# A change to a kernel

A Trainium2 kernel in Tile. Each change is traced through the code before it is run; then its result is given, and at the end why.

## The inputs

From the reference program:

~~~python
D_MODEL = 1024
BATCH = 1
SEQ = 2048
DEPTH = 1
RWKV_HEAD = 64
RWKV_HEADS = 8
RWKV_DIM = RWKV_HEADS * RWKV_HEAD
W_LORA = 64
A_LORA = 64
G_LORA = 128
DECAY_SCALE = math.exp(-0.5)
LNX_EPS = 64e-5
ATT_HEADS = 8
ATT_KV_HEADS = 2
ATT_HEAD = 64
ATT_DIM = ATT_HEADS * ATT_HEAD
KV_DIM = ATT_KV_HEADS * ATT_HEAD
WINDOW = 128
BLOCK = 128
NEG_INF = -1e30
N_EXPERTS = 16
CAPACITY_FACTOR = 2
EXPERT_FF = 1024
NORM_EPS = 1e-6
RWKV_SPLITS = (RWKV_DIM, 2 * RWKV_DIM, 3 * RWKV_DIM, 3 * RWKV_DIM + G_LORA,
               3 * RWKV_DIM + G_LORA + W_LORA, 3 * RWKV_DIM + G_LORA + 2 * W_LORA,
               3 * RWKV_DIM + G_LORA + 2 * W_LORA + A_LORA)
RWKV_COLS = 3 * RWKV_DIM + G_LORA + 2 * W_LORA + 2 * A_LORA
ATT_SPLITS = (ATT_DIM, ATT_DIM + KV_DIM, ATT_DIM + 2 * KV_DIM, ATT_DIM + 2 * KV_DIM + D_MODEL)
IN_COLS = RWKV_COLS + ATT_DIM + 2 * KV_DIM + 2 * D_MODEL
kernel_name = 'hybrid_rwkv7_swa_ec_moe'
~~~

The reference program's inputs, by name, type and shape:

~~~text
x: float32 [1, 2048, 1024]
norm_mix_g: float32 [1, 1024]
w_in: float32 [1, 1024, 4736]
mu_prev: float32 [1, 1920]
mu_next: float32 [1, 1920]
w0_f: float32 [1, 512]
w_up_f: float32 [1, 64, 512]
w0_b: float32 [1, 512]
w_up_b: float32 [1, 64, 512]
a0_f: float32 [1, 512]
a_up_f: float32 [1, 64, 512]
a0_b: float32 [1, 512]
a_up_b: float32 [1, 64, 512]
g_up: float32 [1, 128, 512]
k_k: float32 [1, 512]
k_a: float32 [1, 512]
r_k: float32 [1, 8, 64]
ln_x_w: float32 [1, 512]
ln_x_b: float32 [1, 512]
attn_sink: float32 [1, 8]
w_proj_rwkv: float32 [1, 512, 1024]
w_proj_attn: float32 [1, 512, 1024]
w_out: float32 [1, 1024, 1024]
norm_ffn_g: float32 [1, 1024]
w_router: float32 [1, 1024, 16]
exp_w_gate: float32 [1, 16, 1024, 1024]
exp_w_up: float32 [1, 16, 1024, 1024]
exp_w_down: float32 [1, 16, 1024, 1024]
norm_final_g: float32 [1024]
~~~

## The kernel

This version passes the check below. Parts that the changes do not touch are left out, as marked.

~~~python
import math
from contextlib import ExitStack
import numpy as np
import concourse.bass as bass
import concourse.tile as tile
from concourse import mybir
F32 = mybir.dt.float32
F32R = mybir.dt.float32r
BF16 = mybir.dt.bfloat16
I32 = mybir.dt.int32
AF = mybir.ActivationFunctionType
ALU = mybir.AluOpType
AX = mybir.AxisListType
PSUM = bass.MemoryType.PSUM
T = 2048
D = 1024
KD = D // 128
NQ = 4
QT = T // NQ
NBLK = T // 128
HEADS = 8
NPAIR = 4
C = 32
NSTEP = T // C
DECAY = math.exp(-0.5)
EPS = 1e-6
LN_EPS = 64e-5
NEXP = 16
FF = 1024
CAP = 2 * T // NEXP
VEC = {}
# ... lines 32 to 36 left out
NVEC = _o
class K:
    pass
def w_load(k, src):
    nc = k.nc
    raw = k.wpool.tile([128, KD, 128], F32, name="wraw")
    nc.sync.dma_start(raw, src)
    w = k.wpool.tile([128, 2, KD, 128], F32R, name="w")
    split(nc, w[:, 0], w[:, 1], raw, nc.gpsimd)
    return w
def gemm(k, w, hs):
    nc = k.nc
    ps = k.ps_mm.tile([128, 512], F32, name="mm")
    for i in range(KD):
        nc.tensor.matmul(ps, lhsT=w[:, 0, i], rhs=hs[i][:, 0], start=(i == 0), stop=False)
        nc.tensor.matmul(ps, lhsT=w[:, 0, i], rhs=hs[i][:, 1], start=False, stop=False)
        nc.tensor.matmul(ps, lhsT=w[:, 1, i], rhs=hs[i][:, 0], start=False, stop=(i == KD - 1))
    return ps
def mm3(nc, out, w, x, start=True, stop=True):
    nc.tensor.matmul(out, lhsT=w[0], rhs=x[0], start=start, stop=False)
    nc.tensor.matmul(out, lhsT=w[0], rhs=x[1], start=False, stop=False)
    nc.tensor.matmul(out, lhsT=w[1], rhs=x[0], start=False, stop=stop)
def split(nc, hi, lo, x, eng=None):
    nc.scalar.activation(hi, x, AF.Copy)
    (eng or nc.vector).tensor_sub(lo, x, hi)
def rsqrt(k, pool, y, x):
    nc = k.nc
    yi = y.bitcast(I32)
    nc.vector.tensor_scalar(yi, x.bitcast(I32), 1, None, op0=ALU.logical_shift_right)
    nc.vector.tensor_scalar(yi, yi, -1.0, 1597463007.0, op0=ALU.mult, op1=ALU.add)
    h = pool.tile(list(x.shape), F32, name="rsq_h")
    t = pool.tile(list(x.shape), F32, name="rsq_t")
    nc.vector.tensor_scalar(h, x, -0.5, None, op0=ALU.mult)
    for _ in range(3):
        nc.vector.tensor_mul(t, y, y)
        nc.vector.tensor_mul(t, t, h)
        nc.vector.scalar_tensor_tensor(out=y, in0=t, scalar=1.5, in1=y, op0=ALU.add, op1=ALU.mult)
def h_block(k, b, pool, stats=False):
    nc = k.nc
    hs = []
    acc = None
    for i in range(KD):
        x = k.xpool.tile([128, 512], F32, name="xi", bufs=4 if stats else 2)
        nc.sync.dma_start(x, k.I["xT"][:, i, b * 512:(b + 1) * 512])
        h = pool.tile([128, 2, 512], F32R, name="h")
# ... lines 82 to 85 left out
        if stats:
            sq = k.xpool.tile([128, 512], F32, name="sq", bufs=2)
# ... lines 88 to 93 left out
            else:
                t = k.xpool.tile([128, 512], F32, name="acc", bufs=2)
                nc.vector.tensor_add(t, acc, sq)
                acc = t
    if stats:
        ps = k.ps_mm.tile([128, 4], F32, name="mm")
        for j in range(4):
            nc.tensor.matmul(ps[:, j:j + 1], lhsT=acc[:, j * 128:(j + 1) * 128], rhs=k.ones_d, start=True, stop=True)
        ms = k.xpool.tile([128, 4], F32, name="ms")
        nc.vector.tensor_scalar(ms, ps, EPS, None, op0=ALU.add)
        rs = k.xpool.tile([128, 4], F32, name="rs")
        rsqrt(k, k.xpool, rs, ms)
        pb = k.ps_mm.tile([128, 512], F32, name="mm")
# ... lines 107 to 112 left out
def rwkv_in(k, hblk):
    nc = k.nc
    for ch in range(15):
        w = w_load(k, k.I["w_in"][ch])
        u = k.upool.tile([128, T + 2], F32, name="u")
# ... lines 118 to 122 left out
        s = k.upool.tile([128, T], F32, name="us")
# ... lines 124 to 129 left out
def lora_q(k, q):
    nc = k.nc
    sl = slice(q * QT, (q + 1) * QT)
    res = []
    for i in range(3):
        raw = k.prep.tile([128, QT], F32, name="t0")
        nc.sync.dma_start(raw, k.us[i][:, sl])
        if i == 0:
            nc.scalar.activation(raw, raw, AF.Tanh, scale=0.5)
            nc.vector.tensor_scalar(raw, raw, 0.5, 0.5, op0=ALU.mult, op1=ALU.add)
        elif i == 1:
            nc.scalar.activation(raw, raw, AF.Tanh)
        t = k.prep.tile([128, 2, QT], F32R, name=f"lora{i}")
        split(nc, t[:, 0], t[:, 1], raw, nc.gpsimd)
        res.append(t)
    ps = k.ps_l.tile([128, 4, NPAIR, 2], F32, name="pl")
    for p in range(NPAIR):
        sq = k.prep.tile([128, QT], F32, name="t0")
        nc.sync.dma_start(sq, k.us[3 + 3 * p][:, sl])
        nc.scalar.activation(sq, sq, AF.Square, scale=k.v("k_k", p))
        for j in range(4):
            nc.tensor.matmul(ps[:, j, p], lhsT=sq[:, j * 128:(j + 1) * 128], rhs=k.bones2, start=True, stop=True)
    ss = k.prep.tile([128, 32], F32, name="ss")
    nc.vector.tensor_scalar(ss, ps.rearrange("p j q e -> p (j q e)"), 1e-24, None, op0=ALU.max)
    rn = k.prep.tile([128, 32], F32, name="rn", bufs=2)
    rsqrt(k, k.prep, rn, ss)
    return res, rn.rearrange("p (j q e) -> p j q e", j=4, e=2)
def prep_pair(k, q, p, lora):
    nc = k.nc
    sl = slice(q * QT, (q + 1) * QT)
    pc = slice(p * 128, (p + 1) * 128)
    NC = QT // C
    lora, rn = lora
    kt = k.prep.tile([128, QT], F32, name="kt", bufs=2)
    nc.sync.dma_start(kt, k.us[3 + 3 * p][:, sl])
    rt = k.prep.tile([128, QT], F32, name="rt", bufs=2)
    vt = k.prep.tile([128, QT], F32, name="vt", bufs=2)
    nc.sync.dma_start(rt, k.us[4 + 3 * p][:, sl])
    nc.sync.dma_start(vt, k.us[5 + 3 * p][:, sl])
    pv = k.ps_t.tile([128, 4, 128], F32, name="pt")
    for j in range(4):
        nc.tensor.transpose(pv[:, j], vt[:, j * 128:(j + 1) * 128], k.ident)
    vtok = k.prep.tile([128, 4, 128], F32, name="t0")
# ... lines 173 to 176 left out
    rx = k.prep.tile([128, 4, 2, 64], F32, name="rx")
    nc.vector.tensor_copy(rx, rn[:, :, p, :, None].to_broadcast([128, 4, 2, 64]))
    rb = k.ps_l.tile([128, QT], F32, name="pl")
# ... lines 180 to 182 left out
    kk = k.prep.tile([128, QT], F32, name="kk")
    nc.vector.scalar_tensor_tensor(out=kk, in0=kt, scalar=k.v("k_k", p), in1=rb, op0=ALU.mult, op1=ALU.mult)
    def cv(t):
        return t.rearrange("p (c t) -> p c t", t=C)
    kds = []
    for d in range(2):
        rows = slice(d * 64, (d + 1) * 64)
        pw = k.ps_l.tile([128, QT], F32, name="pl")
        mm3(nc, pw, [k.wup[rows, s, pc] for s in range(2)], [lora[1][rows, s] for s in range(2)])
        th = k.prep.tile([128, QT], F32, name="th", bufs=2)
        nc.scalar.activation(th, pw, AF.Tanh, bias=k.v("w0h", d * 4 + p), scale=0.5)
        nc.vector.tensor_scalar(th, th, 1.0, None, op0=ALU.add)
        cs = k.prep.tile([128, QT], F32, name="cs", bufs=2)
# ... lines 196 to 199 left out
        G = k.prep.tile([128, QT], F32, name="G", bufs=2)
        nc.scalar.activation(G, cs, AF.Exp, scale=-0.5 * DECAY)
        Gi = k.prep.tile([128, QT], F32, name="Gi", bufs=2)
        nc.scalar.activation(Gi, cs, AF.Exp, scale=0.5 * DECAY)
        pa = k.ps_l.tile([128, QT], F32, name="pl")
        mm3(nc, pa, [k.aup[rows, s, pc] for s in range(2)], [lora[2][rows, s] for s in range(2)])
        ta = k.prep.tile([128, QT], F32, name="ta", bufs=2)
        nc.scalar.activation(ta, pa, AF.Tanh, bias=k.v("a0h", d * 4 + p), scale=0.5)
        kd = k.prep.tile([128, QT], F32, name=f"kd{d}")
# ... lines 209 to 213 left out
        KB = k.prep.tile([128, NC, 2, C], F32, name="KB", bufs=2)
        PR = k.prep.tile([128, NC, 2, C], F32, name="PR", bufs=2)
# ... lines 216 to 219 left out
        if d == 0:
            nc.gpsimd.tensor_mul(PR[:, :, 0, 1:], cv(kk)[:, :, 1:], cv(G)[:, :, :C - 1])
            nc.gpsimd.tensor_copy(PR[:, :, 0, 0:1], cv(kk)[:, :, 0:1])
            nc.gpsimd.tensor_copy(k.gc[:, 0, p, q * NC:(q + 1) * NC], cv(G)[:, :, C - 1])
        else:
            nc.gpsimd.tensor_mul(PR[:, :, 0, :C - 1], cv(kk)[:, :, :C - 1], cv(G)[:, :, 1:])
            nc.gpsimd.tensor_copy(PR[:, :, 0, C - 1:], cv(kk)[:, :, C - 1:])
            lo = T // C - (q + 1) * NC
            nc.gpsimd.tensor_copy(k.gc[:, 1, p, lo:lo + NC][:, ::-1], cv(G)[:, :, 0])
        pra = k.pra[d][q]
        for e in range(2):
            nc.sync.dma_start(pra[e * 64:e * 64 + 64, :, p, e],
                              PR[e * 64:e * 64 + 64].rearrange("p (m c) x t -> p m (c x t)", c=2))
        A = k.prep.tile([128, NC, 64], F32, name="A", bufs=2)
        L = k.prep.tile([128, NC, C], F32, name="L", bufs=2)
        for half in range(2):
            pA = k.ps_t.tile([128, 8, 64], F32, name="pt")
            for j in range(8):
                for e in range(2):
                    er = slice(e * 64, (e + 1) * 64)
                    nc.tensor.matmul(pA[64 - e * 64:128 - e * 64, j], lhsT=KB[er, half * 8 + j],
                                     rhs=PR[er, half * 8 + j], start=True, stop=True)
            nc.vector.tensor_mul(A[:, half * 8:half * 8 + 8], pA, k.amask[:, d, o, None, :].to_broadcast([128, 8, 64]))
            nc.scalar.activation(L[:, half * 8:half * 8 + 8], pA[:, :, 0:C], AF.Copy)
        for e in range(2):
            r0 = 64 - e * 64
            nc.sync.dma_start(pra[r0:r0 + 64, :, p, e], A[r0:r0 + 64].rearrange("p (m c) t -> p m (c t)", c=2))
            r0 = (3 - 2 * e - o) * 32
            nc.gpsimd.dma_start(k.lt[d][q][p, e].rearrange("u s t -> s u t"), L[r0:r0 + 32])
        KBh = k.prep.tile([128, NC, 2 * C], F32, name="KBh", bufs=2)
        nc.gpsimd.tensor_mul(KBh, KB.rearrange("p c x t -> p c (x t)"),
                             cv(G)[:, :, (C - 1 if d == 0 else 0), None].to_broadcast([128, NC, 2 * C]))
        KT = k.prep.tile([128, 2, 8, 64], F32, name="KT", bufs=2)
        for half in range(2):
            pT = k.ps_t.tile([128, 4, 2, 64], F32, name="pt")
            for j in range(4):
                c = half * 8 + 2 * j
                nc.tensor.transpose(pT[:, j].rearrange("p e j -> p (e j)"),
                                    KBh[:, c:c + 2].rearrange("p c x -> p (c x)"), k.ident)
            nc.scalar.activation(KT[:, :, half * 4:half * 4 + 4].rearrange("p e c j -> p c e j"), pT, AF.Copy)
        for e in range(2):
            for H in range(2):
                nc.sync.dma_start(k.kt[d][q][64 - e * 64:128 - e * 64, p, H], KT[H * 64:H * 64 + 64, e])
    bg = k.prep.tile([128, 2, QT], F32, name="bg")
    nc.gpsimd.tensor_add(kds[0], kds[0], kds[1])
    nc.vector.scalar_tensor_tensor(out=kds[1], in0=rt, scalar=k.v("r_k", p), in1=kds[0], op0=ALU.mult, op1=ALU.mult)
    pb = k.ps_l.tile([128, QT], F32, name="pl")
    nc.tensor.matmul(pb, lhsT=k.bones, rhs=kds[1], start=True, stop=True)
    nc.vector.tensor_mul(bg[:, 0], pb, vt)
    nc.scalar.activation(bg[:, 0], bg[:, 0], AF.Identity, bias=k.v("ln_b", p))
    pg = k.ps_l.tile([128, QT], F32, name="pl")
    mm3(nc, pg, [k.gup[:, s, pc] for s in range(2)], [lora[0][:, s] for s in range(2)])
    nc.scalar.activation(bg[:, 1], pg, AF.Copy)
    nc.sync.dma_start(k.bg[q][:, p], bg)
def invert(k, q, d):
    nc = k.nc
    N = k.inv.tile([128, C, C], F32, name="N")
    nc.sync.dma_start(N, k.lt[d][q].rearrange("p h u s t -> (p h u) s t"))
    X = k.inv.tile([128, C, C], F32, name="X")
    tmp = k.inv.tile([128, C, C], F32, name="tmp")
    nc.gpsimd.memset(X, 0.0)
    nc.gpsimd.memset(X.rearrange("p s t -> p (s t)")[:, 0:C * C:C + 1], 1.0)
    for i in range(1, C):
        if d == 0:
            t, r = i, slice(0, i)
        else:
            t, r = C - 1 - i, slice(C - i, C)
        col = N[:, r, t]
        nc.vector.tensor_mul(tmp[:, :i, :i], X[:, r, r], col[:, None, :].to_broadcast([128, i, i]))
        nc.vector.tensor_reduce(out=X[:, r, t], in_=tmp[:, :i, :i], op=ALU.add, axis=AX.X)
    nc.sync.dma_start(k.xt[d][q].rearrange("p h u s t -> (p h u) s t"), X)
def qkv(k, hblk):
    nc = k.nc
    for j in range(6):
        w = w_load(k, k.I["w_in"][15 + j])
        for b in range(NQ):
            ps = gemm(k, w, hblk[b])
            ev = k.evac.tile([128, 512], F32, name="ev")
            if j < 4:
                nc.vector.scalar_tensor_tensor(out=ev, in0=ps, scalar=0.125, in1=k.rstd[:, b],
                                               op0=ALU.mult, op1=ALU.mult)
                nc.sync.dma_start(k.qt[b][:, j], ev)
                continue
            nc.vector.tensor_mul(ev, ps, k.rstd[:, b])
            if j == 4:
                nc.sync.dma_start(k.kT[:, b * 512:(b + 1) * 512], ev)
            else:
                pv = k.ps_t.tile([128, 4, 128], F32, name="pt")
                for i in range(4):
                    nc.tensor.transpose(pv[:, i], ev[:, i * 128:(i + 1) * 128], k.ident)
                ev2 = k.evac.tile([128, 4, 128], F32, name="ev")
                nc.vector.tensor_copy(ev2, pv)
                nc.sync.dma_start(k.va[b * 512:(b + 1) * 512].rearrange("(j t) c -> t j c", t=128), ev2)
class Gates:
    def __init__(self, k, pool, h0):
        self.k, self.pool, self.h = k, pool, h0
        self.b = 0
        self.todo = [(b, j) for b in range(NQ) for j in range(16)]
        self.w = []
        self.i = 0
    def load(self):
        n = len(self.w)
        if n < len(self.todo):
            self.w.append(w_load(self.k, self.k.I["w_in"][21 + self.todo[n][1]]))
    def run(self, n, after=None):
        k, nc = self.k, self.k.nc
        with ExitStack() as es:
            if after is not None:
                es.enter_context(k.tc.issue_after(after))
            while n and self.todo:
                b, j = self.todo[0]
                if self.i == 0:
                    if j == 0:
                        self.rs = k.evac.tile([128, 512], F32, name="rs")
                        nc.sync.dma_start(self.rs, k.rsd[:, b])
                        if b:
                            self.h = h_block(k, b, self.pool)
                    while len(self.w) < 2 and len(self.w) < len(self.todo):
                        self.load()
                    self.ps = k.ps_mm.tile([128, 512], F32, name="mm")
                i, t = divmod(self.i, 3)
                w, h = self.w[0], self.h[i]
                nc.tensor.matmul(self.ps, lhsT=w[:, t // 2, i], rhs=h[:, t % 2], start=(self.i == 0),
                                 stop=(self.i == 3 * KD - 1))
                n -= 1
                self.i += 1
                if self.i == 3 * KD:
                    self.i = 0
                    self.todo.pop(0)
                    self.w.pop(0)
                    ev = k.evac.tile([128, 512], F32, name="ev")
                    nc.vector.tensor_mul(ev, self.ps, self.rs)
                    nc.scalar.activation(ev, ev, AF.Tanh, scale=0.5)
                    nc.scalar.dma_start(k.gl[b][:, j], ev)
def mixers(k):
    nc, tc = k.nc, k.tc
    with ExitStack() as es:
        hA = es.enter_context(tc.tile_pool(name="hA", bufs=8))
        k.wpool = es.enter_context(tc.tile_pool(name="wpool", bufs=2))
        with ExitStack() as e1:
            rp = e1.enter_context(tc.tile_pool(name="rstd_p", bufs=1))
            k.rstd = rp.tile([128, NQ, 512], F32, name="rstd")
            k.ps_mm = e1.enter_context(tc.tile_pool(name="ps_mm", bufs=4, space=PSUM))
            k.ps_t = e1.enter_context(tc.tile_pool(name="ps_t1", bufs=2, space=PSUM))
            hB = e1.enter_context(tc.tile_pool(name="hB", bufs=24))
            k.upool = e1.enter_context(tc.tile_pool(name="upool", bufs=1))
            hblk = []
            with tc.tile_pool(name="xpool", bufs=1) as k.xpool:
                for b in range(NQ):
                    hblk.append(h_block(k, b, hB if b else hA, True))
            rwkv_in(k, hblk)
            k.evac = e1.enter_context(tc.tile_pool(name="evac1", bufs=3))
# ... lines 372 to 374 left out
        k.evac = es.enter_context(tc.tile_pool(name="evac", bufs=2))
        k.xpool = es.enter_context(tc.tile_pool(name="xpool2", bufs=1))
        k.ps_mm = es.enter_context(tc.tile_pool(name="ps_mm2", bufs=1, space=PSUM))
        gates = Gates(k, hA, hblk[0])
        with tc.tile_pool(name="inv", bufs=1, side="right") as k.inv:
            stage1(k, gates)
        if k.stop == "stage1":
            return
        stage2(k, gates)
def stage1(k, gates):
    nc, tc = k.nc, k.tc
    with ExitStack() as es:
        k.ps_l = es.enter_context(tc.tile_pool(name="ps_l", bufs=4, space=PSUM))
        k.ps_t = es.enter_context(tc.tile_pool(name="ps_t", bufs=3, space=PSUM))
        k.prep = es.enter_context(tc.tile_pool(name="prep", bufs=1))
        c = es.enter_context(tc.tile_pool(name="lora_w", bufs=1))
        k.smask = c.tile([128, QT + 1], F32, name="smask")
        nc.sync.dma_start(k.smask, k.I["smask"])
        k.amask = c.tile([128, 2, 2, 64], F32, name="amask")
        nc.sync.dma_start(k.amask, k.I["amask"])
        for n in ("wup", "aup", "gup"):
            t = k.prep.tile([128, 512], F32, name="t0")
            nc.sync.dma_start(t, k.I[n])
            hl = c.tile([128, 2, 512], F32R, name=n)
            split(nc, hl[:, 0], hl[:, 1], t)
            setattr(k, n, hl)
        for q in (0, 3, 1, 2):
            lora = lora_q(k, q)
            for p in range(NPAIR):
                prep_pair(k, q, p, lora)
                gates.run(48)
            for d in range(2):
                invert(k, q, d)
class Chain:
    BUFS = 2
    def __init__(self, k, d):
        self.k, self.d = k, d
        self.tiles = {}
        self.units = [(g, e, o) for g in range(2) for e in range(2) for o in range(2)]
        self.W = [k.chl.tile([128, 2, 2, 2, 2, 64], F32, name=f"W{d}{i}", bufs=1) for i in range(self.BUFS)]
        for W in self.W:
            k.nc.gpsimd.memset(W, 0.0)
    def load(self, m):
        if m >= NSTEP // 2:
            return
        k, d, nc = self.k, self.d, self.k.nc
        mm = m if d == 0 else NSTEP // 2 - 1 - m
        q, mq = divmod(mm, 8)
        if m % 4 == 0:
            self.X = k.chx.tile([128, 2, 8, C], F32, name="X")
            cs = slice(mq // 4 * 8, mq // 4 * 8 + 8)
            for e in range(2):
                for o in range(2):
                    r = (3 - 2 * e - o) * 32
                    for g in range(2):
                        nc.sync.dma_start(self.X[r:r + 32, g], k.xt[d][q][2 * g + o, e, cs].rearrange("c s t -> s c t"))
        PRA = k.chl.tile([128, NPAIR, 2, 2, 2, C], F32, name=f"PRA{d}")
        nc.sync.dma_start(PRA.rearrange("p a e c x t -> p (a e c x t)"), k.pra[d][q][:, mq].rearrange("p a e x -> p (a e x)"))
        if m % 2 == 0:
            self.KT = k.chl.tile([128, NPAIR, 2, 2, 64], F32, name=f"KT{d}")
            b2 = 2 * (mq // 2)
            nc.sync.dma_start(self.KT.rearrange("p a h c t -> p (a h) (c t)"),
                              k.kt[d][q][:, :, :, b2:b2 + 2].rearrange("p a h c t -> p (a h) (c t)"))
        W = self.W[m % self.BUFS]
        src = k.vtok[q][mq * 64:mq * 64 + 64].rearrange("(c s) e o g i -> s c e o (g i)", s=C)
        for e in range(2):
            for o in range(2):
                r = (2 - 2 * e + o) * 32
                nc.sync.dma_start(W[r:r + 32, :, o, e].rearrange("p c g i -> p c (g i)"), src[:, :, e, o])
        self.tiles[m] = (PRA, self.KT, W, self.X)
    def step(self, s, y):
        k, d, nc = self.k, self.d, self.k.nc
        c = s if d == 0 else NSTEP - 1 - s
        c8, ci, cj = c % 8, c % 4, c % 2
        PRA, KT, W, X = self.tiles[s // 2]
        W = W[:, cj]
        ps = k.ps_c.tile([128, 512], F32, name=f"ps{d}")
        units = self.units
        def qd(x):
            return slice(x * 32, x * 32 + 32)
        def er(e):
            return slice(e * 64, e * 64 + 64)
        with k.tc.high_priority(offset=k.chain_lead):
            for g, e, o in units:
                u = 3 - 2 * e - o
                mm = nc.tensor.matmul(ps[qd(u), g * 64:g * 64 + 64], lhsT=PRA[:, 2 * g + o, e, cj, 0],
                                      rhs=W[:, o, e, g], start=True, stop=True, tile_position=(0, u * 32))
            self.mark = mm.ins
            ur = k.st.tile([128, 128], F32, name=f"ur{d}")
            nc.scalar.activation(ur, ps[:, 0:128], AF.Copy)
            for g, e, o in units:
                u = 3 - 2 * e - o
                nc.tensor.matmul(ps[qd(u), 128 + g * 64:192 + g * 64], lhsT=X[qd(u), g, c8],
                                 rhs=ur[qd(u), g * 64:g * 64 + 64], start=True, stop=True, tile_position=(u * 32, u * 32))
            for e in range(2):
                for o in range(2):
                    u = 3 - 2 * e - o
                    nc.scalar.activation(W[qd(u), o, e].rearrange("p g i -> p (g i)"), ps[qd(u), 128:256], AF.Copy)
            if s + 1 < NSTEP:
                Wn = self.W[(s + 1) // 2 % self.BUFS][:, 1 - cj]
                gcb = k.gc[:, d, :, s].rearrange("p (g o) -> p o g", o=2)
                SG = k.st.tile([128, 2, 2, 64], F32, name=f"SG{d}")
                for e in range(2):
                    nc.gpsimd.tensor_mul(SG[er(e)], W[er(e), :, e], gcb[er(e), :, :, None].to_broadcast([64, 2, 2, 64]))
                for g, e, o in units:
                    f0 = 256 + (o * 2 + g) * 64
                    nc.tensor.matmul(ps[er(e), f0:f0 + 64], lhsT=KT[er(1 - e), 2 * g + o, ci % 2, ci // 2],
                                     rhs=W[er(1 - e), o, e, g], start=True, stop=True,
                                     tile_position=(64 - e * 64, e * 64))
                for e in range(2):
                    nc.vector.tensor_add(Wn[er(e), :, e],
                                         ps[er(e), 256:].rearrange("p (o g i) -> p o g i", o=2, g=2), SG[er(e)])
        for g, e, o in units:
            nc.tensor.matmul(y[qd(ci), 2 * g + o, e], lhsT=PRA[:, 2 * g + o, e, cj, 1], rhs=W[:, o, e, g],
                             start=True, stop=True, tile_position=(0, ci * 32))
def finish_rwkv(k, b, y):
    nc = k.nc
    q, bq = divmod(b, 4)
    bg = k.ln.tile([128, NPAIR, 2, 128], F32, name="bgl")
    nc.sync.dma_start(bg, k.bg[q][:, :, :, bq * 128:(bq + 1) * 128])
    y3 = y.rearrange("p (h i) -> p h i", h=8)
    m = k.ln.tile([128, 8], F32, name="m")
# ... lines 497 to 499 left out
    sq = k.ln.tile([128, 8, 64], F32, name="sq")
    nc.scalar.activation(sq, y3, AF.Square)
    v = k.ln.tile([128, 8], F32, name="v")
    nc.vector.tensor_reduce(out=v, in_=sq, op=ALU.add, axis=AX.X)
    nc.vector.tensor_scalar(v, v, 1.0 / 64, LN_EPS, op0=ALU.mult, op1=ALU.add)
    r = k.ln.tile([128, 8], F32, name="r")
    rsqrt(k, k.ln, r, v)
    nc.vector.tensor_mul(y3, y3, r[:, :, None].to_broadcast([128, 8, 64]))
    pt = k.ps_a.tile([128, 4, 128], F32, name="pa")
    for p in range(NPAIR):
        nc.tensor.transpose(pt[:, p], y[:, p * 128:(p + 1) * 128], k.ident)
    yt = k.ln.tile([128, NPAIR, 128], F32, name="yt")
# ... lines 512 to 516 left out
def attention(k, b):
# ... lines 518 to 521 left out
    W = nk * 128
    off = (lo - (b - 1)) * 128
    qr = k.att.tile([128, 4, 128], F32, name="qr")
    nc.sync.dma_start(qr, k.qt[q][:, :, bq * 128:(bq + 1) * 128])
    kr = k.att.tile([128, 384], F32, name="kr")
    nc.sync.dma_start(kr[:, :W], k.kT[:, lo * 128:hi * 128])
    vs = k.att.tile([128, 3, 128], F32, name="vs")
    nc.sync.dma_start(vs[:, :nk], k.va[lo * 128:hi * 128].rearrange("(b t) c -> t b c", t=128))
    qs = k.att.tile([128, 2, 4, 128], F32R, name="qs")
    split(nc, qs[:, 0], qs[:, 1], qr, nc.gpsimd)
    ks = k.att.tile([128, 2, 384], F32R, name="ks")
    split(nc, ks[:, 0, :W], ks[:, 1, :W], kr[:, :W], nc.gpsimd)
    den = k.att.tile([128, 8], F32, name="den")
    av = k.ps_a.tile([128, 8, 64], F32, name="pa")
    for kv in range(2):
        rows = slice(kv * 64, kv * 64 + 64)
        mx = k.att.tile([128, 4], F32, name="mx")
        sc = []
        for i in range(4):
            ps = k.ps_a.tile([128, 384], F32, name="pa")
            mm3(nc, ps[:, :W], [qs[rows, s, i] for s in range(2)], [ks[rows, s, :W] for s in range(2)])
            t = k.att.tile([128, 384], F32, name="sc", bufs=8)
            nc.vector.tensor_tensor_reduce(out=t[:, :W], in0=ps[:, :W], in1=k.abias[:, kv * 4 + i, off:off + W],
                                           scale=1.0, scalar=-3e38, op0=ALU.add, op1=ALU.max,
                                           accum_out=mx[:, i:i + 1])
            sc.append(t)
        sk = k.vr("sink")[:, kv * 4:kv * 4 + 4]
        nm = k.att.tile([128, 4], F32, name="nm")
        nc.vector.tensor_max(nm, mx, sk)
        nc.vector.tensor_scalar(nm, nm, -1.0, None, op0=ALU.mult)
        es = k.att.tile([128, 4], F32, name="es")
# ... lines 553 to 555 left out
        for i in range(4):
            nc.scalar.activation(sc[i][:, :W], sc[i][:, :W], AF.Exp, bias=nm[:, i:i + 1], accum_out=d4[:, i:i + 1])
        nc.vector.tensor_add(d4, d4, es)
        for c in range(nk):
            pt = k.ps_a.tile([128, 4, 128], F32, name="pa")
            for i in range(4):
                nc.tensor.transpose(pt[:, i], sc[i][:, c * 128:(c + 1) * 128], k.ident)
            pT = k.att.tile([128, 4, 128], F32, name="pT", bufs=4)
            nc.vector.tensor_copy(pT, pt)
            for i in range(4):
                nc.tensor.matmul(av[:, 2 * i + kv], lhsT=pT[:, i], rhs=vs[:, c, rows],
                                 start=(kv == 0 and c == 0 and i == 0), stop=(c == nk - 1), skip_group_check=True)
    nc.vector.reciprocal(den, den)
    yq = k.att.tile([128, 8, 64], F32, name="yq")
    nc.vector.tensor_mul(yq, av, den[:, :, None].to_broadcast([128, 8, 64]))
    yp = k.ps_a.tile([128, 4, 128], F32, name="pa")
    for i in range(4):
        nc.tensor.transpose(yp[:, i], yq[:, 2 * i:2 * i + 2].rearrange("p v d -> p (v d)"), k.ident)
    ya = k.att.tile([128, 4, 128], F32, name="yat")
    nc.scalar.activation(ya, yp, AF.Copy)
    nc.scalar.dma_start(k.ya[q][:, :, bq * 128:(bq + 1) * 128], ya)
def stage2(k, gates):
    nc, tc = k.nc, k.tc
    k.chain_lead = 1200
    with ExitStack() as es:
        k.st = es.enter_context(tc.tile_pool(name="st", bufs=2))
        k.chx = es.enter_context(tc.tile_pool(name="chx", bufs=4))
        k.chl = es.enter_context(tc.tile_pool(name="chl", bufs=Chain.BUFS))
        k.ln = es.enter_context(tc.tile_pool(name="ln", bufs=1))
        k.att = es.enter_context(tc.tile_pool(name="att", bufs=1, side="right"))
        yp = es.enter_context(tc.tile_pool(name="yp", bufs=4))
        k.ps_c = es.enter_context(tc.tile_pool(name="ps_c", bufs=1, space=PSUM))
        k.ps_y = es.enter_context(tc.tile_pool(name="ps_y", bufs=1, space=PSUM))
        k.ps_a = es.enter_context(tc.tile_pool(name="ps_a", bufs=3, space=PSUM))
        cst = es.enter_context(tc.tile_pool(name="c2", bufs=1, side="right"))
        k.abias = cst.tile([128, 8, 384], F32, name="abias")
        nc.sync.dma_start(k.abias, k.I["abias"])
        ch = [Chain(k, d) for d in range(2)]
        for d in range(2):
            with tc.high_priority(offset=k.chain_lead):
                ch[d].load(0)
        for i in range(NBLK):
            y = [k.ps_y.tile([128, NPAIR, 2, 64], F32, name=f"y{d}") for d in range(2)]
            old = []
            for d in range(2):
                b = i if d == 0 else NBLK - 1 - i
                if i >= NBLK // 2:
                    old.append(yp.tile([128, 512], F32, name="yold"))
                    nc.sync.dma_start(old[d], k.ypart[b])
            for j in range(4):
                for d in range(2):
                    if j % 2 == 0:
                        with tc.high_priority(offset=k.chain_lead):
                            ch[d].load(2 * i + j // 2 + 1)
                    ch[d].step(4 * i + j, y[d])
                    gates.run(6, after=ch[d].mark)
            for d in range(2):
                b = i if d == 0 else NBLK - 1 - i
                src = y[d].rearrange("p a e i -> p (a e i)")
                acc = yp.tile([128, 512], F32, name="yacc", bufs=3)
                if i < NBLK // 2:
                    with tc.high_priority(offset=k.chain_lead):
                        nc.scalar.activation(acc, src, AF.Copy)
                    nc.scalar.dma_start(k.ypart[b], acc)
                else:
                    with tc.high_priority(offset=k.chain_lead):
                        nc.vector.tensor_add(acc, src, old[d])
                    with tc.high_priority(offset=500):
                        finish_rwkv(k, b, acc)
            attention(k, i)
def stage3(k):
    nc, tc = k.nc, k.tc
    with ExitStack() as es:
        wo = es.enter_context(tc.tile_pool(name="wo", bufs=1))
        k.wpool = es.enter_context(tc.tile_pool(name="wpool3", bufs=2))
        yb = es.enter_context(tc.tile_pool(name="yb", bufs=1))
        mp = es.enter_context(tc.tile_pool(name="mp", bufs=1))
        gp = es.enter_context(tc.tile_pool(name="gp", bufs=2))
        xp = es.enter_context(tc.tile_pool(name="xp", bufs=1))
        ps_m = es.enter_context(tc.tile_pool(name="ps_m", bufs=4, space=PSUM))
        ps_t = es.enter_context(tc.tile_pool(name="ps_t3", bufs=1, space=PSUM))
        ps_l = es.enter_context(tc.tile_pool(name="ps_l3", bufs=1, space=PSUM))
        gf = xp.tile([128, D], F32, name="gf")
        nc.sync.dma_start(gf, k.I["g_ffn"].to_broadcast([128, D]))
        wr = xp.tile([128, KD, NEXP], F32, name="wr")
        nc.sync.dma_start(wr, k.I["w_router"])
        wos = wo.tile([128, 2, KD, D], F32R, name="wos")
        for i in range(KD):
            raw = k.wpool.tile([128, D], F32, name="wraw")
# ... lines 645 to 648 left out
        for b in range(NQ):
            ys = []
            for src in (k.yr, k.ya):
                raw = gp.tile([128, 4, QT], F32, name="yraw", bufs=1)
                nc.sync.dma_start(raw, src[b])
                t = yb.tile([128, 2, 4, QT], F32R, name="ysp", bufs=2)
                split(nc, t[:, 0], t[:, 1], raw)
                ys.append(t)
            mg = mp.tile([128, 2, KD, QT], F32R, name="mg")
            for j in range(KD):
                w = w_load(k, k.I["w_proj"][j])
                gl = gp.tile([128, 2, QT], F32, name="gl")
                nc.sync.dma_start(gl, k.gl[b].rearrange("p (a j) t -> p a j t", a=2)[:, :, j])
                m = []
                for a in range(2):
                    ps = ps_m.tile([128, 512], F32, name="pm")
# ... lines 665 to 671 left out
            for tt in range(4):
                t0 = b * QT + tt * 128
                tid = b * 4 + tt
                x = xp.tile([128, D], F32, name="x1", bufs=2)
                nc.sync.dma_start(x, k.I["x"][t0:t0 + 128])
                for half in range(2):
                    hs = slice(half * 512, half * 512 + 512)
                    ps = ps_m.tile([128, 512], F32, name="pm")
# ... lines 680 to 684 left out
                h2 = xp.tile([128, D], F32, name="h2", bufs=2)
                ss = xp.tile([128, 1], F32, name="ss3")
                nc.scalar.activation(h2, x, AF.Square, accum_out=ss)
                nc.vector.tensor_scalar(ss, ss, 1.0 / D, EPS, op0=ALU.mult, op1=ALU.add)
                rs = xp.tile([128, 1], F32, name="rs3")
# ... lines 690 to 692 left out
                hT = xp.tile([128, KD, 128], F32, name="hT")
                for half in range(2):
                    pt = ps_t.tile([128, 4, 128], F32, name="pt3", bufs=2)
# ... lines 696 to 698 left out
                pl = ps_l.tile([128, NEXP], F32, name="plg")
# ... lines 700 to 702 left out
def softmax16(k, pool, lg, out):
    nc = k.nc
    m = pool.tile([128, 1], F32, name="smx")
    nc.vector.tensor_reduce(out=m, in_=lg, op=ALU.max, axis=AX.X)
    nc.vector.tensor_scalar(m, m, -1.0, None, op0=ALU.mult)
    s = pool.tile([128, 1], F32, name="sms")
    e = pool.tile([128, NEXP], F32, name="sme")
    nc.scalar.activation(e, lg, AF.Exp, bias=m, accum_out=s)
    nc.vector.reciprocal(s, s)
    nc.vector.tensor_scalar(out, e, s, None, op0=ALU.mult)
def route(k, es):
    nc, tc = k.nc, k.tc
    rp = es.enter_context(tc.tile_pool(name="rp", bufs=1))
    k.pos = rp.tile([128, NBLK, NEXP], F32, name="pos")
    k.r5 = rp.tile([128, NBLK, NEXP, 5], BF16, name="r5")
    k.iota = rp.tile([128, CAP], BF16, name="iota")
    with ExitStack() as e2:
        tp = e2.enter_context(tc.tile_pool(name="rtmp", bufs=1))
        ps = e2.enter_context(tc.tile_pool(name="ps_r", bufs=2, space=PSUM))
        same = tp.tile([128, 128], F32, name="same")
        nc.sync.dma_start(same, k.I["same_e"])
        less = tp.tile([128, 128], F32, name="less")
        nc.sync.dma_start(less, k.I["less_e"])
        rmask = tp.tile([128, 256], F32, name="rmask")
        nc.sync.dma_start(rmask, k.I["rmask"])
        iof = tp.tile([128, CAP + NBLK + 1], F32, name="iof")
        nc.sync.dma_start(iof, k.I["iota"])
        nc.vector.tensor_copy(k.iota, iof[:, :CAP])
        aT = tp.tile([128, 2, 128], F32, name="aT")
        pa = ps.tile([128, 2, 128], F32, name="pr")
# ... lines 733 to 736 left out
        junk = tp.tile([128, 256], F32, name="junk")
        cur = tp.tile([128, 1], I32, name="cur")
        cand = tp.tile([128, 1], I32, name="cand")
        mi = tp.tile([128, 1], I32, name="mi")
        cnt = tp.tile([128, 1], F32, name="cnt")
        nc.vector.memset(cur, 0)
        nc.vector.memset(cand, 1 << 29)
        for bit in range(29, -1, -1):
            nc.vector.tensor_scalar(junk, aTf, cand.bitcast(F32)[:, 0:1], None, op0=ALU.is_ge, op1=ALU.add,
                                    accum_out=cnt)
            pc = ps.tile([128, 1], F32, name="pr")
# ... lines 748 to 753 left out
        sel = tp.tile([128, 2, 256], F32, name="sel")
        cum = tp.tile([128, 2, 256], F32, name="cum")
        tot = tp.tile([128, 2, 2], F32, name="tot")
# ... lines 757 to 760 left out
        po = ps.tile([128, 2, 4], F32, name="pr")
        nc.tensor.matmul(po[:, 0], lhsT=less, rhs=tot.rearrange("p a b -> p (a b)"), start=True, stop=True)
        nc.tensor.matmul(po[:, 1], lhsT=same, rhs=tot.rearrange("p a b -> p (a b)"), start=True, stop=True)
        off = tp.tile([128, 2, 4], F32, name="off")
# ... lines 765 to 778 left out
        pp = ps.tile([128, 2, 128], F32, name="pr")
# ... lines 780 to 785 left out
        rem = tp.tile([128, NBLK, NEXP], F32, name="rem")
# ... lines 787 to 791 left out
def stage4(k, out):
    nc, tc = k.nc, k.tc
    with ExitStack() as es:
        route(k, es)
        oh = es.enter_context(tc.tile_pool(name="oh", bufs=3))
        ip = es.enter_context(tc.tile_pool(name="ip", bufs=3))
        xg = es.enter_context(tc.tile_pool(name="xg", bufs=2))
        xt = es.enter_context(tc.tile_pool(name="xtp", bufs=2))
        wr = es.enter_context(tc.tile_pool(name="wr4", bufs=3))
        ws = es.enter_context(tc.tile_pool(name="ws4", bufs=3))
        hp = es.enter_context(tc.tile_pool(name="hp", bufs=2))
        yp = es.enter_context(tc.tile_pool(name="yp4", bufs=2))
        fp = es.enter_context(tc.tile_pool(name="fp", bufs=2))
        ps_t = es.enter_context(tc.tile_pool(name="ps_t4", bufs=2, space=PSUM))
        ps_g = es.enter_context(tc.tile_pool(name="ps_g", bufs=2, space=PSUM))
        ps_y = es.enter_context(tc.tile_pool(name="ps_y4", bufs=4, space=PSUM))
        gf = fp.tile([128, D], F32, name="gfin", bufs=1)
        nc.sync.dma_start(gf, k.I["g_fin"].to_broadcast([128, D]))
        def slots(e):
            ps = ps_t.tile([128, 2, 5], F32, name="pt4")
            for t in range(NBLK):
                o = oh.tile([128, CAP], BF16, name="o")
# ... lines 814 to 817 left out
            g = ip.tile([128, 2, 5], F32, name="g")
            nc.vector.tensor_copy(g, ps)
            idx = ip.tile([128, 2], I32, name="idx")
            nc.vector.scalar_tensor_tensor(out=idx, in0=g[:, :, 0], scalar=128.0, in1=g[:, :, 1],
                                           op0=ALU.mult, op1=ALU.add)
            tv = ip.tile([128, 2], F32, name="tv")
# ... lines 824 to 826 left out
            for h in range(2):
                x.append(xg.tile([128, D], F32, name="x"))
                gather(x[h], k.h2, idx[:, h:h + 1])
            return idx, tv, x
        def gather(dst, src, idx):
            nc.gpsimd.indirect_dma_start(out=dst, out_offset=None, in_=src,
                                         in_offset=bass.IndirectOffsetOnAxis(ap=idx, axis=0))
        def turn(x, xs, h):
            for half in range(2):
                pt = ps_t.tile([128, 4, 128], F32, name="pt4")
                for i in range(4):
                    nc.tensor.transpose(pt[:, i], x[h][:, (half * 4 + i) * 128:(half * 4 + i + 1) * 128], k.ident)
                sl = (slice(None), slice(half * 4, half * 4 + 4), slice(h * 128, h * 128 + 128))
                nc.scalar.activation(xs[:, 0][sl], pt, AF.Copy)
                nc.vector.tensor_sub(xs[:, 1][sl], pt, xs[:, 0][sl])
        def load(n):
            raw = wr.tile([128, 3, KD, 128], F32, name="raw")
            nc.sync.dma_start(raw, k.I["w_exp"][n // KD, n % KD])
            return raw
        def weights(raw):
            wg = ws.tile([128, 2, 2, KD, 128], F32R, name="wg")
            split(nc, wg[:, 0], wg[:, 1], raw[:, 0:2])
            wd = ws.tile([128, 2, KD * 128], F32R, name="wd")
            split(nc, wd[:, 0], wd[:, 1], raw[:, 2].rearrange("p a b -> p (a b)"))
            return wg, wd
        def norm(z, n, to):
            j = fp.tile([128, D], F32, name="jf", bufs=1)
            ss = fp.tile([128, n], F32, name="ssf")
# ... lines 855 to 857 left out
            rs = fp.tile([128, n], F32, name="rsf")
# ... lines 859 to 867 left out
        def down(e, f, hd, wd, py):
            for h in range(2):
                for n in range(2):
                    mm3(nc, py[h * 2 + n], [hd[:, s, h * 128:h * 128 + 128] for s in range(2)],
                        [wd[:, s, n * 512:n * 512 + 512] for s in range(2)], start=(f == 0), stop=(f == KD - 1))
        def result(py, idx, tv):
            for h in range(2):
                ys = yp.tile([128, D], F32, name="ys")
                for n in range(2):
                    nc.vector.tensor_scalar(ys[:, n * 512:n * 512 + 512], py[h * 2 + n], tv[:, h:h + 1], None,
                                            op0=ALU.mult)
                nc.gpsimd.indirect_dma_start(out=k.x2, out_offset=bass.IndirectOffsetOnAxis(ap=idx[:, h:h + 1], axis=0),
                                             in_=ys, in_offset=None, compute_op=ALU.add)
        def last_result(py, idx, tv, z):
            for h in range(2):
                for n in range(2):
                    sl = slice(n * 512, n * 512 + 512)
                    nc.vector.scalar_tensor_tensor(out=z[h][:, sl], in0=py[h * 2 + n], scalar=tv[:, h:h + 1],
                                                   in1=z[h][:, sl], op0=ALU.mult, op1=ALU.add)
                norm([z[h]], 1, lambda i, row: nc.gpsimd.indirect_dma_start(
                    out=out, out_offset=bass.IndirectOffsetOnAxis(ap=idx[:, h:h + 1], axis=0), in_=row, in_offset=None))
        def tiles(i):
            if i < NBLK // 2:
                zf.append([fp.tile([128, D], F32, name="zf", bufs=6) for _ in range(2)])
                for j in range(2):
                    nc.sync.dma_start(zf[i][j], k.x2[(2 * i + j) * 128:(2 * i + j + 1) * 128])
            if i >= 2:
                t0 = 2 * (i - 2) * 128
                norm(zf[i - 2], 2, lambda j, row: nc.sync.dma_start(out[t0 + j * 128:t0 + j * 128 + 128], row))
        zf = []
        N = NEXP * KD
# ... lines 899 to 901 left out
        xs_n = xt.tile([128, 2, KD, CAP], F32R, name="xs")
# ... lines 903 to 905 left out
        for n in range(N + 1):
            e, f = divmod(n, KD)
            if n < N:
# ... lines 909 to 915 left out
                pg = ps_g.tile([128, 2, CAP], F32, name="pg")
# ... lines 917 to 920 left out
                sg = hp.tile([128, CAP], F32, name="sg")
                nc.scalar.activation(sg, pg[:, 0], AF.Silu)
                nc.vector.tensor_mul(sg, pg[:, 1], sg)
                hd = hp.tile([128, 2, CAP], F32R, name="hd")
# ... lines 925 to 935 left out
            if f == 0:
                py = [ps_y.tile([128, 512], F32, name="py") for _ in range(4)]
            prev = (e, f, hd, wd, py, idx, tv)
            if e + 1 < NEXP:
                if f == 1:
                    nxt = slots(e + 1)
                elif f == 3:
                    xs_n = xt.tile([128, 2, KD, CAP], F32R, name="xs")
# ... lines 944 to 946 left out
            elif f == 1:
                zl = [xg.tile([128, D], F32, name="x") for _ in range(2)]
# ... lines 949 to 953 left out
def constants(k):
    nc, tc = k.nc, k.tc
    I = k.I
    c = k.const
    def ld(name, shape, dt=F32):
        t = c.tile(shape, dt, name=name)
        nc.sync.dma_start(t, I[name])
        return t
    vec = c.tile([128, NVEC + 15 + 8 + 8 + 4 + 4], F32, name="vec")
# ... lines 963 to 968 left out
    def rng(n):
        return vec[:, cols[n][0]:cols[n][1]]
# ... lines 971 to 982 left out
    k.gc = c.tile([128, 2, NPAIR, T // C], F32, name="gc")
def build(tc, I, out, stop=None, mk=None):
    k = K()
    k.tc, k.nc, k.I, k.stop = tc, tc.nc, I, stop
    with ExitStack() as es:
        dp = es.enter_context(tc.tile_pool(name="dram", bufs=1, space=bass.MemoryType.DRAM))
        def dram(n, s, dt=F32):
            t = mk(n, s, dt) if mk else None
            return dp.tile(list(s), dt, name=n) if t is None else t
# ... lines 992 to 994 left out
        k.lt = [[dram(f"lt{d}{q}", (4, 2, 16, C, C)) for q in range(NQ)] for d in range(2)]
        k.xt = [[dram(f"xt{d}{q}", (4, 2, 16, C, C)) for q in range(NQ)] for d in range(2)]
# ... lines 997 to 1008 left out
        k.const = es.enter_context(tc.tile_pool(name="const", bufs=1))
# ... lines 1010 to 1013 left out
        k.aff = k.const.tile([128, NBLK, NEXP], F32, name="aff")
# ... lines 1015 to 1018 left out
def kernel(**inputs):
# ... lines 1020 to 1024 left out
    I = {n: nc.dram_tensor(n, a.shape, mybir.dt.from_np(a.dtype), kind="ExternalInput").ap()
         for n, a in arrays.items()}
    out = nc.dram_tensor("out", (T, D), F32, kind="ExternalOutput").ap()
# ... lines 1028 to 1031 left out
def layout(inp):
    g = {n: np.asarray(v) for n, v in inp.items()}
    f = np.float32
    A = {}
# ... lines 1036 to 1058 left out
    def put(n, a):
        v[:, VEC[n][0]:VEC[n][1]] = a
# ... lines 1061 to 1117 left out
~~~

## The check

Each version is built for the chip and then run in the instruction-level simulator with its race detector on. The run must end, and the outputs must be finite and agree with the reference within bounds. A version can fail by a data race, a semaphore race, a deadlock, NaN or inf, wrong values, a read of memory that it has not written, or a refusal by the build. The simulator fills memory that was never written with NaN and refuses most reads of bytes that still belong to an earlier tile. Tile gives a tile its slot at its first write; tiles of one tag take their slots in the order in which the code first writes them, while other ready work may be reordered; a deadlock over slots is found when the kernel is built.

## Change 1, to the kernel above

~~~diff
--- before.py
+++ after.py
@@ -154,7 +154,7 @@
     rn = k.prep.tile([128, 32], F32, name="rn", bufs=2)
     rsqrt(k, k.prep, rn, ss)
     return res, rn.rearrange("p (j q e) -> p j q e", j=4, e=2)
-def prep_pair(k, q, p, lora):
+def prep_pair(k, q, p, lora, between):
     nc = k.nc
     sl = slice(q * QT, (q + 1) * QT)
     pc = slice(p * 128, (p + 1) * 128)
@@ -237,10 +237,11 @@
             for j in range(8):
                 for e in range(2):
                     er = slice(e * 64, (e + 1) * 64)
-                    nc.tensor.matmul(pA[64 - e * 64:128 - e * 64, j], lhsT=KB[er, half * 8 + j],
-                                     rhs=PR[er, half * 8 + j], start=True, stop=True)
+                    mm = nc.tensor.matmul(pA[64 - e * 64:128 - e * 64, j], lhsT=KB[er, half * 8 + j],
+                                          rhs=PR[er, half * 8 + j], start=True, stop=True)
             nc.vector.tensor_mul(A[:, half * 8:half * 8 + 8], pA, k.amask[:, d, o, None, :].to_broadcast([128, 8, 64]))
             nc.scalar.activation(L[:, half * 8:half * 8 + 8], pA[:, :, 0:C], AF.Copy)
+            between(mm.ins)
         for e in range(2):
             r0 = 64 - e * 64
             nc.sync.dma_start(pra[r0:r0 + 64, :, p, e], A[r0:r0 + 64].rearrange("p (m c) t -> p m (c t)", c=2))
@@ -271,23 +272,30 @@
     mm3(nc, pg, [k.gup[:, s, pc] for s in range(2)], [lora[0][:, s] for s in range(2)])
     nc.scalar.activation(bg[:, 1], pg, AF.Copy)
     nc.sync.dma_start(k.bg[q][:, p], bg)
-def invert(k, q, d):
-    nc = k.nc
-    N = k.inv.tile([128, C, C], F32, name="N")
-    nc.sync.dma_start(N, k.lt[d][q].rearrange("p h u s t -> (p h u) s t"))
-    X = k.inv.tile([128, C, C], F32, name="X")
-    tmp = k.inv.tile([128, C, C], F32, name="tmp")
-    nc.gpsimd.memset(X, 0.0)
-    nc.gpsimd.memset(X.rearrange("p s t -> p (s t)")[:, 0:C * C:C + 1], 1.0)
-    for i in range(1, C):
-        if d == 0:
-            t, r = i, slice(0, i)
-        else:
-            t, r = C - 1 - i, slice(C - i, C)
-        col = N[:, r, t]
-        nc.vector.tensor_mul(tmp[:, :i, :i], X[:, r, r], col[:, None, :].to_broadcast([128, i, i]))
-        nc.vector.tensor_reduce(out=X[:, r, t], in_=tmp[:, :i, :i], op=ALU.add, axis=AX.X)
-    nc.sync.dma_start(k.xt[d][q].rearrange("p h u s t -> (p h u) s t"), X)
+class Invert:
+    def __init__(self, k, d, q):
+        self.k, self.d, self.q = k, d, q
+        self.i = 0
+    def run(self, n):
+        k, d, q, nc = self.k, self.d, self.q, self.k.nc
+        if self.i == 0:
+            self.N = k.inv.tile([128, C, C], F32, name="N")
+            nc.sync.dma_start(self.N, k.lt[d][q].rearrange("p h u s t -> (p h u) s t"))
+            self.X = k.inv.tile([128, C, C], F32, name="X")
+            self.tmp = k.inv.tile([128, C, C], F32, name="tmp")
+            nc.gpsimd.memset(self.X, 0.0)
+            nc.gpsimd.memset(self.X.rearrange("p s t -> p (s t)")[:, 0:C * C:C + 1], 1.0)
+            self.i = 1
+        X, N, tmp = self.X, self.N, self.tmp
+        for i in range(self.i, min(C, self.i + n)):
+            t, r = (i, slice(0, i)) if d == 0 else (C - 1 - i, slice(C - i, C))
+            col = N[:, r, t]
+            nc.vector.tensor_mul(tmp[:, :i, :i], X[:, r, r], col[:, None, :].to_broadcast([128, i, i]))
+            nc.vector.tensor_reduce(out=X[:, r, t], in_=tmp[:, :i, :i], op=ALU.add, axis=AX.X)
+        self.i = min(C, self.i + n)
+        if self.i == C:
+            nc.sync.dma_start(k.xt[d][q].rearrange("p h u s t -> (p h u) s t"), X)
+            self.i = C + 1
 def qkv(k, hblk):
     nc = k.nc
     for j in range(6):
@@ -376,8 +384,8 @@
         k.xpool = es.enter_context(tc.tile_pool(name="xpool2", bufs=1))
         k.ps_mm = es.enter_context(tc.tile_pool(name="ps_mm2", bufs=1, space=PSUM))
         gates = Gates(k, hA, hblk[0])
-        with tc.tile_pool(name="inv", bufs=1, side="right") as k.inv:
-            stage1(k, gates)
+        k.inv = es.enter_context(tc.tile_pool(name="inv", bufs=1))
+        stage1(k, gates)
         if k.stop == "stage1":
             return
         stage2(k, gates)
@@ -398,13 +406,15 @@
             hl = c.tile([128, 2, 512], F32R, name=n)
             split(nc, hl[:, 0], hl[:, 1], t)
             setattr(k, n, hl)
-        for q in (0, 3, 1, 2):
+        for q, inv in ((0, None), (3, (0, 0)), (1, (1, 3)), (2, (0, 1))):
+            inv = inv and Invert(k, *inv)
+            def between(mark):
+                gates.run(12, after=mark)
+                if inv:
+                    inv.run(2)
             lora = lora_q(k, q)
             for p in range(NPAIR):
-                prep_pair(k, q, p, lora)
-                gates.run(48)
-            for d in range(2):
-                invert(k, q, d)
+                prep_pair(k, q, p, lora, between)
 class Chain:
     BUFS = 2
     def __init__(self, k, d):
@@ -560,7 +570,7 @@
             pt = k.ps_a.tile([128, 4, 128], F32, name="pa")
             for i in range(4):
                 nc.tensor.transpose(pt[:, i], sc[i][:, c * 128:(c + 1) * 128], k.ident)
-            pT = k.att.tile([128, 4, 128], F32, name="pT", bufs=4)
+            pT = k.att.tile([128, 4, 128], F32, name="pT", bufs=3)
             nc.vector.tensor_copy(pT, pt)
             for i in range(4):
                 nc.tensor.matmul(av[:, 2 * i + kv], lhsT=pT[:, i], rhs=vs[:, c, rows],
@@ -583,17 +593,21 @@
         k.chl = es.enter_context(tc.tile_pool(name="chl", bufs=Chain.BUFS))
         k.ln = es.enter_context(tc.tile_pool(name="ln", bufs=1))
         k.att = es.enter_context(tc.tile_pool(name="att", bufs=1, side="right"))
-        yp = es.enter_context(tc.tile_pool(name="yp", bufs=4))
+        yp = es.enter_context(tc.tile_pool(name="yp", bufs=3))
         k.ps_c = es.enter_context(tc.tile_pool(name="ps_c", bufs=1, space=PSUM))
         k.ps_y = es.enter_context(tc.tile_pool(name="ps_y", bufs=1, space=PSUM))
         k.ps_a = es.enter_context(tc.tile_pool(name="ps_a", bufs=3, space=PSUM))
         cst = es.enter_context(tc.tile_pool(name="c2", bufs=1, side="right"))
-        k.abias = cst.tile([128, 8, 384], F32, name="abias")
-        nc.sync.dma_start(k.abias, k.I["abias"])
+        k.abias = cst.tile([128, 8, 384], BF16, name="abias")
+        for i in range(8):
+            t = k.att.tile([128, 384], F32, name="sc", bufs=8)
+            nc.sync.dma_start(t, k.I["abias"][:, i])
+            nc.vector.tensor_copy(k.abias[:, i], t)
         ch = [Chain(k, d) for d in range(2)]
         for d in range(2):
             with tc.high_priority(offset=k.chain_lead):
                 ch[d].load(0)
+        late = [Invert(k, *x) for x in ((1, 2), (0, 2), (1, 1), (0, 3), (1, 0))]
         for i in range(NBLK):
             y = [k.ps_y.tile([128, NPAIR, 2, 64], F32, name=f"y{d}") for d in range(2)]
             old = []
@@ -609,10 +623,14 @@
                             ch[d].load(2 * i + j // 2 + 1)
                     ch[d].step(4 * i + j, y[d])
                     gates.run(6, after=ch[d].mark)
+                if late:
+                    late[0].run(3)
+                    if late[0].i > C:
+                        late.pop(0)
             for d in range(2):
                 b = i if d == 0 else NBLK - 1 - i
                 src = y[d].rearrange("p a e i -> p (a e i)")
-                acc = yp.tile([128, 512], F32, name="yacc", bufs=3)
+                acc = yp.tile([128, 512], F32, name="yacc", bufs=2)
                 if i < NBLK // 2:
                     with tc.high_priority(offset=k.chain_lead):
                         nc.scalar.activation(acc, src, AF.Copy)
~~~

### Trace

1. The diff, hunk by hunk.
 - `prep_pair` gains the argument `between`. The last pA matmul is kept as `mm`, and `between(mm.ins)` runs once per `half`.
 - `invert` becomes class `Invert` with `run(n)`. It uses the same tags N, X and tmp of `k.inv`, and the rows are done in slices.
 - The `inv` pool moves from the right side to the left, in `es`, so it also lives through stage2.
 - In stage1, q=0 has no inversion, q=3 carries (d,q)=(0,0), q=1 carries (1,3), and q=2 carries (0,1). `gates.run(48)` becomes 12 per `between`.
 - In attention, pT goes from 4 to 3 bufs.
 - In stage2, `yp` goes from 4 to 3 and yacc from 3 to 2. `abias` becomes BF16, staged through tag "sc".
 - A list `late` holds (1,2), (0,2), (1,1), (0,3), (1,0). It is served by `late[0].run(3)` at the indentation of `for d`, so once per `j`.

2. Space for the longer life of `inv`. N, X and tmp are each 32*32*4 = 4096 bytes per partition, 12288 in all, newly present in stage2. The savings are pT 2048, yold 2048, yacc 2048, and abias 8*384*2 = 6144, which is 12288 in all. The stage2 total does not grow. In stage1 the same 12288 bytes only change side.

3. Does the gate work still add up? Within a pair, the printed loops are `for d in range(2)` and `for half in range(2)`, four calls of 12, which equals the old 48. The definition of `o` is left out; the printed indentation puts A, L and the half loop directly under `for d`. `Gates.run` handles `after` through `issue_after`, as stage2 already calls it. The mark is a PE matmul traced earlier, so an edge from later PE work points backwards in program order and forms no cycle.

4. Are the stage1 inversions complete? Each q has 4*4 = 16 calls of `run(2)`. The first call does rows 1 and 2 and sets `self.i` to 3. The eighth leaves 17 and the fifteenth leaves 31. The sixteenth does row 31, sets 32 and issues the store to `k.xt`. The first call follows `lora_q` of the next q, so `lt[0][0]` was stored during q=0, `lt[1][3]` during q=3, and `lt[0][1]` during q=1. All three are written before they are read. There is no seventeenth call that would repeat the store.

5. Do the slots of N, X and tmp with bufs=1 cause a cycle? The inversions are strictly successive in trace order, and each ends with its own store before the next one's first write. The next `dma_start(self.N...)` waits for the last `tensor_mul` of the previous one, and the memset of X waits for the store. Neither waits on anything later.

6. Is BF16 `abias` legal and filled? Eight "sc" tiles (bufs=8) receive `k.I["abias"][:, i]`, and `nc.vector.tensor_copy(k.abias[:, i], t)` casts SBUF to SBUF. In `tensor_tensor_reduce` it is `in1` from SBUF beside an fp32 PSUM `in0`, so only one tensor input is in PSUM. The Trainium skill says VectorE computes in fp32 internally. The values are filled in layout lines that are left out, so the rounding cannot be measured here. -1e30 stays in BF16's range.

7. The yold and yacc rotation. Each `i` makes two yold and two yacc tiles. With 3 yold slots, the third and fourth allocations wait for the adds of the previous block, which precede them. With 2 yacc slots, the first yacc of block i+1 waits for the store or `finish_rwkv` of block i, also earlier work. No backward wait appears.

8. How many calls does a late inversion take? `run(3)` does rows 1 to 3 on the first call, leaving `self.i` = 4. After the fifth it is 16, and after the tenth it is 31. The eleventh does row 31, sets 32, stores X to `k.xt` and sets 33, so `late[0].i > C` pops it. That is eleven calls each. With s = 4i+j the calls come at the end of each s:
 - (1,2): s = 0..10
 - (0,2): s = 11..21
 - (1,1): s = 22..32
 - (0,3): s = 33..43
 - (1,0): s = 44..54

9. When is each `xt` read? `ch[d].load(2 * i + j // 2 + 1)` runs at even j, so load m is traced at s = 2(m-1), before that s's `late` call. X is read when `m % 4 == 0`. For d=0, q = m//8. For d=1, mm = 31-m.
 - m=0: `xt[0][0]` and `xt[1][3]` (mm=31), both done in stage1.
 - m=8, s=14: `xt[0][1]` from stage1, and `xt[1][2]` (mm=23), stored at s=10. Both in time.
 - m=16, s=30: `xt[0][2]`, stored at s=21, in time. For d=1, mm=15, `divmod(15, 8)` = (1,7), so the read is `k.xt[1][1]`, whose only store is traced at s=32.
 - m=24, s=46: `xt[0][3]`, stored at s=43, in time. For d=1, mm=7, q=0, so the read is `xt[1][0]`, stored only at s=54.

10. Could another line fill `xt[1][1]` before s=30? Stage1 now makes only (0,0), (1,3) and (0,1), and the old loop `for d in range(2): invert(k, q, d)` that stored all of them is removed. `xt` is one DRAM tile per (d,q), so no neighbouring store covers it. Dependencies follow trace order: the read at i=7, j=2 has no earlier writer to wait for, and the store at i=8, j=0 is ordered behind it as write after read. High priority on the load moves it no later. Thus X[r:r+32, g] for d=1 is taken from DRAM that nothing has written, and the step at s=32 uses it as `lhsT=X[qd(u), g, c8]`.

11. Weighing. Space, stage1 inversions, gates and slot reuse close. The read of `k.xt[1][1]` at s=30 precedes its only store in program order on every schedule, and `k.xt[1][0]` at s=46 repeats the fault. The tile is read before its first write, which should show as a read of never-written memory. If the simulator lets the DMA through, the NaN fill would reach the chain matmuls, a less likely first report. The forecast is a failure by the unwritten read.

Verdict before the run: it reads memory that it has not written, or goes out of bounds (chance of passing: 3 in 100).

### Result

The version produced NaN or inf.

~~~text
NonfiniteError: xt11_101 has 8192 nan elements, 100%
~~~

## Trying a fix

Steps 9 and 10 found this fault. `xt11_101` is `k.xt[1][1]`, and the 8192 elements are one load slice, 8*32*32, all NaN. The added `late[0].run(3)` is too slow. Fewer calls per inversion, in the same order, must meet both `xt[1][1]` and `xt[1][0]` deadlines.

~~~diff
--- before.py
+++ after.py
@@ -625,5 +625,5 @@
                     gates.run(6, after=ch[d].mark)
                 if late:
-                    late[0].run(3)
+                    late[0].run(4)
                     if late[0].i > C:
                         late.pop(0)
~~~

With four rows per call, 31 rows take eight calls. Stores fall at s=7, 15, 23, 31 and 39, while the first loads that need them come at s=14, 30, 30, 46 and 46. Every store therefore precedes its reads. No tile, slot or byte is added. The remaining risk is a value error hidden so far, chiefly the BF16 rounding of `abias`, whose values are left out; it weighs little. Chance of passing: 91 in 100.

The patched version passed the check.

The run confirms that the shorter schedule removes the NaN and that the outputs agree; the patched version was not run on a chip. The patch cures the order and gives up nothing of the change: each late inversion is only cut into larger slices. By count, finishing (1,2) before the block loop would also meet both deadlines; that was not tried.

## Why change 1 failed

The rule comes from the code: `Chain.load` must be traced after the `Invert` that stores its `k.xt` tile, because a dependency reaches back only to writers already traced. Before the change, stage1 called `invert` for both d of every q, so all stores preceded any chain load. By the code a chip would be harmed too: the chain would use whatever bytes DRAM held as its inverse.

The trace in hindsight. The cause was right; the kind of report was not. Steps 8, 9 and 10 decided it, and their counts hold. Step 11 is false in expecting a report of "a read of never-written memory" and in calling the NaN fill "a less likely first report": the message reports the NaN fill, and it names the DRAM tile, not a result of the chain matmuls.

Step 7 is false in "Each `i` makes two yold": they exist only for `i >= NBLK // 2`. It is false also in "the third and fourth allocations wait": with three slots the third takes a free one, and the fourth is the first to wait. Its conclusion of no backward wait stands.

Step 3 rested partly on the left-out line for `o`, step 6 on the left-out bias values. The patched version keeps these parts of the change and passes, which settles the space, gate and BF16 doubts for this check only.

To carry over. When a computation is cut into slices spread over a loop that also consumes its results, count the calls each unit needs and compare the trip of its final store with the trip of the first prefetching load, for every direction and block.
